# A change to a kernel

A Trainium2 kernel in raw Bass. Each change is traced through the code before it is run; then its result is given, and at the end why.

## The inputs

From the reference program:

~~~python
D_MODEL = 2048
BATCH = 1
SEQ = 256
DEPTH = 1
CHUNK = 64
Q_BLOCK = 128
MIX_WIDTH = D_MODEL
ATTN_WIDTH = MIX_WIDTH // 2
RET_WIDTH = MIX_WIDTH - ATTN_WIDTH
ATTN_HEADS = 8
HEAD_DIM = ATTN_WIDTH // ATTN_HEADS
KV_HEADS = 2
KV_WIDTH = KV_HEADS * HEAD_DIM
IDX_HEADS = 16
IDX_DIM = 64
TOPK_MAX = 256
RET_HEADS = 8
RET_DK = RET_WIDTH // RET_HEADS
RET_DV = RET_WIDTH // RET_HEADS
ROT_BASE = 10000.0
N_GROUPS = 4
EXPERTS_PER_GROUP = 8
N_EXPERTS = N_GROUPS * EXPERTS_PER_GROUP
TOP_EXPERTS = 2
EXPERT_FF = D_MODEL // 4
EPS = 1e-6
IN_SPLITS = (ATTN_WIDTH, KV_WIDTH, KV_WIDTH,
             IDX_HEADS * IDX_DIM, IDX_DIM, IDX_HEADS,
             RET_WIDTH, RET_WIDTH, RET_WIDTH, RET_WIDTH)
IN_WIDTH = sum(IN_SPLITS)
kernel_name = "hybrid_dsa_retention_hmoe"
_drawn_inputs = setup_inputs
def setup_inputs(seed: int = 0) -> dict:
    key = jax.random.key(seed)
    ks = jax.random.split(key, 16)
    f32 = jnp.float32
    def nrm(k, shape, fan_in):
        return jax.random.normal(k, shape, f32) * (fan_in ** -0.5)
    def gain(k, shape):
        return 1.0 + 0.01 * jax.random.normal(k, shape, f32)
    return {
        "x": jax.random.normal(ks[0], (BATCH, SEQ, D_MODEL), f32),
        "norm1_g": gain(ks[1], (DEPTH, D_MODEL)),
        "w_in": nrm(ks[2], (DEPTH, D_MODEL, IN_WIDTH), D_MODEL),
        "q_norm_g": gain(ks[3], (DEPTH, HEAD_DIM)),
        "k_norm_g": gain(ks[4], (DEPTH, HEAD_DIM)),
        "idx_k_ln_w": gain(ks[5], (DEPTH, IDX_DIM)),
        "idx_k_ln_b": 0.01 * jax.random.normal(ks[6], (DEPTH, IDX_DIM), f32),
        "ret_norm_g": gain(ks[7], (DEPTH, RET_WIDTH)),
        "w_out": nrm(ks[8], (DEPTH, MIX_WIDTH, D_MODEL), MIX_WIDTH),
        "norm2_g": gain(ks[9], (DEPTH, D_MODEL)),
        "w_group": nrm(ks[10], (DEPTH, D_MODEL, N_GROUPS), D_MODEL),
        "w_router": nrm(ks[11], (DEPTH, N_GROUPS, D_MODEL, EXPERTS_PER_GROUP), D_MODEL),
        "w1": nrm(ks[12], (DEPTH, N_EXPERTS, D_MODEL, EXPERT_FF), D_MODEL),
        "w3": nrm(ks[13], (DEPTH, N_EXPERTS, D_MODEL, EXPERT_FF), D_MODEL),
        "w2": nrm(ks[14], (DEPTH, N_EXPERTS, EXPERT_FF, D_MODEL), EXPERT_FF),
    }
def setup_inputs(seed=0):
    import zlib
    import numpy as np
    out = dict(_drawn_inputs(seed))
    spreads = {}
    factors = {'q_norm_g': 5.297,
     'k_norm_g': 6.074,
     'idx_k_ln_b': 4.309,
     'ret_norm_g': 4.447,
     'norm2_g': 3.047}
    for name, (base, spread) in spreads.items():
        noise = np.random.default_rng([zlib.crc32(name.encode()), seed]).standard_normal(out[name].shape)
        drawn = base * np.exp(spread * noise) if base else spread * noise
        out[name] = __import__('jax').numpy.asarray(drawn.astype(out[name].dtype))
    for name, factor in factors.items():
        out[name] = (out[name] * factor).astype(out[name].dtype)
    return out
~~~

## The kernel

This version passes the check below. Parts that the changes do not touch are left out, as marked.

~~~python
import math
from contextlib import ExitStack
import numpy as np
import concourse.bass as bass
from concourse import mybir
F32 = mybir.dt.float32
F32R = mybir.dt.float32r
I32 = mybir.dt.int32
U32 = mybir.dt.uint32
ALU = mybir.AluOpType
ACT = mybir.ActivationFunctionType
AX = mybir.AxisListType.X
P = 128
SEQ, D = 256, 2048
TH = SEQ // P
C = D // P
CHUNK = 64
HEADS, HD, KV = 8, 128, 2
IH, ID = 16, 64
TOPK = min(256, SEQ // 4)
GROUPS, PER_GROUP = 4, 8
EXPERTS, FF = 32, 512
J = FF // P
EPS = 1e-6
IN_WIDTH = 1024 + 256 + 256 + 1024 + 64 + 16 + 4 * 1024
AQ, AK, AV, IQ, IK, IW, RQ, RK, RV, RG = 0, 1024, 1280, 1536, 2560, 2624, 2640, 3664, 4688, 5712
NB = 512
IN_BLOCKS = ([(IQ, NB), (IQ + NB, 304), (IQ + NB + 304, 288)] + [(AQ, NB), (AQ + NB, NB), (AK, NB)]
             + [(RQ + i * NB, NB) for i in range(8)])
BLOCKS = len(IN_BLOCKS)
SLOTS = 32
TEAM = P // SLOTS
PAIRS = TEAM // 2
WIDE = FF // 2
TEAMS = EXPERTS // TEAM
PASSES = SEQ // SLOTS
SENT, HIDDEN, OFF = -3.0e38, -1.0e38, -1.0e30
BLOCK_UNITS = 8
UNITS_IN = BLOCK_UNITS * BLOCKS
OUT_BLOCKS = D // NB
OUT_ORDER = ([(nb, e) for half in range(2) for nb in range(2) for e in range(4 * half, 4 * half + 4)]
             + [(nb, e) for nb in range(2, OUT_BLOCKS) for e in range(BLOCK_UNITS)])
UNITS = UNITS_IN + len(OUT_ORDER)
FLAT_FREE = 65
OUT_DONE = [UNITS_IN + OUT_ORDER.index((nb, BLOCK_UNITS - 1)) + 1 for nb in range(OUT_BLOCKS)]
RAW = 4
SPLIT = 4
NARROW = UNITS - 8
X_PARTS = TH
RING, EXTRA = 8, 4
UP_CHUNKS, DOWN_CHUNKS = 4 * TEAM, 2 * TEAM
TEAM_CHUNKS = UP_CHUNKS + DOWN_CHUNKS
LAST_GROUP = TEAM_CHUNKS - TEAM
LAST_PIECES = [(0, 2, 0, 2), (0, 1, 2, 2), (1, 1, 2, 2)]
STORES = [(0, 2), (2, 1), (3, 1)]
IDENT, BEFORE, ONES, COS, SIN, REL, IOTA = 0, 128, 256, 384, 512, 640, 896
GID = IOTA + SEQ + 8
CONSTS = GID + EXPERTS
SSQ, RSTD, QKS, QKR, MU, VAR, M8, NEG, SUM, RCP, RETS, RETR, EPS_AT, SSQ2, RSTD2, SLOT_RSTD = (
    0, 2, 4, 24, 44, 48, 52, 68, 84, 100, 116, 132, 148, 150, 158, 160)
LOG_GAMMA = [math.log1p(-2.0 ** (-5 - h)) for h in range(HEADS)]
def first_slot(k):
    return (k + EXTRA) % RING
def chunk_slot(k):
    return k % RING
def first_landed(k):
    return 16 * ((k - EXTRA) // RING + 1)
FIRST_FILLS = [1 + sum(k % RING == slot for k in range(RING + EXTRA, TEAM_CHUNKS)) for slot in range(RING)]
def fills(slot):
    return 3 if slot % 2 == 0 else 1
def chunk_landed(k):
    slot = chunk_slot(k)
    before = k // RING if slot % 2 == 0 else 0
    return 16 * (FIRST_FILLS[slot] - fills(slot) + before + 1)
def build(nc, x, norm1_g, w_in, q_norm_g, k_norm_g, idx_k_ln_w, idx_k_ln_b, ret_norm_g, w_out,
          norm2_g, w_group, w_router, w1, w3, w2, consts, out):
    ctx = ExitStack()
    with ctx:
        def sb(name, shape, dt=F32):
            return ctx.enter_context(nc.sbuf_tensor(name, shape, dt))
        def sem(name):
            return ctx.enter_context(nc.semaphore(name))
        base = (nc.sbuf_base + 31) // 32 * 32
        ring = sb("ring", [P, RING, 4096])
        def under_ring(name, at, n, dt=F32, parts=P):
            return nc.alloc_sbuf_tensor_at(name, [parts, n], dt, offset=base + 4 * at)
        FLAT = TH * IN_WIDTH
# ... lines 88 to 96 left out
        W_HI, W_LO = (4096, 0), (6144, 2048)
# ... lines 98 to 114 left out
        ps = ctx.enter_context(nc.psum_tensor("ps", [P, 8, 512], F32))
        proj = flat[:, :].rearrange("p (t n) -> p t n", t=TH)
        ident = const[:, IDENT:IDENT + P]
        before = const[:, BEFORE:BEFORE + P]
# ... lines 119 to 146 left out
        def zhi(c, n=1):
            return zT_half[c // 8][:, c % 8 * SEQ:(c % 8 + n) * SEQ]
        def zlo(c, n=1):
            return zT_half[c // 8][:, 2048 + c % 8 * SEQ:2048 + (c % 8 + n) * SEQ]
        def x2_block(th, nb):
            return xs[:, th, nb * NB:(nb + 1) * NB].rearrange("p (i c) -> p c i", c=C)
        def z_block(th, nb):
            return z[:, th, :].rearrange("p (c i) -> p c i", c=C)[:, :, nb * 32:nb * 32 + 32]
        def mixedT(c, n=1):
            base = (IN_WIDTH if c >= 4 else 0) + (c % 4) * SEQ
            return flat[:, base:base + n * SEQ]
        stage_g = half_buf[:, 1024:1088]
        stage_r = half_buf[:, 1088:1600].rearrange("p (g n) -> p g n", g=GROUPS)
        GATES = EXPERTS + GROUPS
# ... lines 161 to 180 left out
        def hm_lhsT(m, j):
            at = SLOTS * (2 * (m % 2) + j // 2)
            return hm_T[:, 2 * (m // 2) + j % 2, at:at + SLOTS]
# ... lines 184 to 192 left out
        landed = [sem(f"landed{i}") for i in range(RING)]
        x_in = [sem(f"x_in{i}") for i in range(X_PARTS)]
        ident_in, const_in, g1_in, gains_in = sem("ident_in"), sem("const_in"), sem("g1_in"), sem("gains_in")
        g_turned, g_ready = sem("g_turned"), sem("g_ready")
# ... lines 197 to 203 left out
        z_turned = sem("z_turned")
        zT_hi_done, zT_lo_done = sem("zT_hi_done"), sem("zT_lo_done")
        zT_by_act, zT_by_dve = sem("zT_by_act"), sem("zT_by_dve")
        warmed, ssq_done, root_done, rstd_ready = sem("warmed"), sem("ssq_done"), sem("root_done"), sem("rstd_ready")
# ... lines 208 to 235 left out
        def s(*us):
            return [("s", u, "dve") for u in us]
        def a(kind, *what):
            return [(kind, w, "act") for w in what]
# ... lines 240 to 250 left out
        def freed(n):
            who = uses[n][2]
            signal = {"act": act_freed, "dve": dve_freed, "inner": inner_ready}[who]
            return signal, sum(1 for w in uses[:n + 1] if w[2] == who)
        def bank(kind, what):
            return ps[:, 4 + number[(kind, what)] % 4, :]
        def zT_part(nb, th):
            return zT[:, nb % 2, :, th * P:(th + 1) * P]
        def block_cols(pos):
            return IN_BLOCKS[pos]
        def unit(u):
            if u >= UNITS_IN:
                nb, e = OUT_ORDER[u - UNITS_IN]
                return BLOCKS + nb, (2 * e, 2 * e + 1), NB
            pos, e = u // BLOCK_UNITS, u % BLOCK_UNITS
            return pos, (2 * e, 2 * e + 1), block_cols(pos)[1]
        def split_slot(u):
            return u % SPLIT if u < NARROW else u % 2
        def split(part, u):
            at = part[split_slot(u) // 2] + split_slot(u) % 2 * 1024
            return w_split[:, at:at + 2 * unit(u)[2]]
        def raw(u):
            n = 2 * unit(u)[2]
            at = u // 2 % RAW * 2048 + u % 2 * n
            return raw_buf[:, at:at + n]
        def width(th):
            return (th + 1) * P
        block = ctx.enter_context(nc.Block())
        @block.sync
        def _(sp):
            def load_x(th):
                sp.dma_start(xs[:, th, :], x_t[:, th, :]).then_inc(x_in[th], 16)
            sp.dma_start(ident, consts[:, IDENT:IDENT + P]).then_inc(ident_in, 16)
            load_x(0)
            load_x(1)
            def load(k, number, dst=None, signal=None):
                if k < UP_CHUNKS:
                    pair, up, half, m = k // 8, k // 4 % 2, k // 2 % 2, k % 2
                    expert = bass.ds(number * TEAM + 2 * pair + m, 1)
                    src = (w3_v if up else w1_v)[expert, :, half * 4096:(half + 1) * 4096]
                else:
                    half, m = (k - UP_CHUNKS) // TEAM, k % TEAM
                    src = w2_v[bass.ds(number * TEAM + m, 1), half]
                if dst is None:
                    dst, signal = ring[:, chunk_slot(k), :], landed[chunk_slot(k)]
                sp.dma_start(dst, src.rearrange("o p n -> (o p) n")).then_inc(signal, 16)
            def load_matrix(k, number):
                pair, up, m = k // 8, k // 4 % 2, k // 2 % 2
                src = (w3_v if up else w1_v)[bass.ds(number * TEAM + 2 * pair + m, 1)]
                slot = chunk_slot(k)
                sp.dma_start(ring[:, slot:slot + 2, :].rearrange("p a n -> p (a n)"),
                             src.rearrange("o p n -> (o p) n")).then_inc(landed[slot], 16)
            def load_first(k):
                if k < RING:
                    load(k, 0, ring[:, first_slot(k), :], landed[first_slot(k)])
                else:
                    load(k, 0, extra[k - RING][:, 0:4096], extra_landed[k - RING])
# ... lines 308 to 346 left out
            def matrices(it, number):
                for k in range(0, UP_CHUNKS, 2):
                    sp.wait_ge(ring_used, it * TEAM_CHUNKS + (k + 1 - RING + 1))
                    load_matrix(k, number)
            def team(it, number):
                matrices(it, number)
                for k in range(UP_CHUNKS, TEAM_CHUNKS):
                    sp.wait_ge(ring_used, it * TEAM_CHUNKS + (k - RING + 1))
                    load(k, number)
# ... lines 356 to 373 left out
            def load_residual_place(cols):
                src = w1_v[2, :, 0:4096].rearrange("p (t n) -> p t n", t=TH)
                sp.dma_start(xs[:, :, cols], src[:, :, cols]).then_inc(extra_landed[0], 16)
# ... lines 377 to 449 left out
        def _(act):
            def norm_root(dst, src, n, signal):
                nc.scalar.activation(dst, src, ACT.Sqrt, bias=st[:, EPS_AT:EPS_AT + 1], scale=1.0 / n).then_inc(signal, 1)
# ... lines 453 to 458 left out
            def round_z(k):
                act.wait_ge(z_turned, k + 1)
                for c in (2 * k, 2 * k + 1):
                    nc.scalar.activation(zhi(c), ps[:, k, c % 2 * 256:(c % 2 + 1) * 256],
                                         ACT.Copy, scale=g_col[:, c:c + 1]).then_inc(zT_hi_done, 1)
            def square_x(th):
                nc.scalar.activation((half_buf, idx_buf)[th][:, :], xs[:, th, :], ACT.Square,
                                     accum_out=st[:, SSQ + th:SSQ + th + 1]).then_inc(ssq_done, 1)
            def round_unit(u):
                if u == 0:
                    act.wait_ge(raw_first, 16)
                else:
                    act.wait_ge(raw_landed[u // 2 % RAW], 16 * (u // 2 // RAW + 1))
                if u >= NARROW + 2:
                    act.wait_ge(unit_used, u - 1)
                elif u >= SPLIT:
                    act.wait_ge(unit_used, u - SPLIT + 1)
                nc.scalar.copy(split(W_HI, u), raw(u)).then_inc(hi_done, 1)
            def evacuate(pos):
                col, n = block_cols(pos)
                act.wait_ge(unit_used, BLOCK_UNITS * (pos + 1))
                for th in range(TH):
                    nc.scalar.activation(proj[:, th, col:col + n], ps[:, 2 * (pos % 2) + th, 0:n],
                                         ACT.Silu if col >= RG else ACT.Copy,
                                         scale=st[:, RSTD + th:RSTD + th + 1]).then_inc(evacuated, 1)
            def take(kind, what, dst, extra=None, func=None):
                act.wait_ge(bank_full, number[(kind, what)] + 1)
                if extra is not None:
                    act.wait_ge(*extra)
                src = bank(kind, what)
                src = src[:, 0:dst.shape[-1]] if len(dst.shape) == 2 else src
                if func is None:
                    nc.scalar.copy(dst, src).then_inc(act_freed, 1)
                else:
                    nc.scalar.activation(dst, src, func).then_inc(act_freed, 1)
            def flat2(ap):
                return ap.rearrange("p c t -> p (c t)")
            dots = [(th, jj, par) for th, jn in ((0, 2), (1, 4)) for jj in range(jn) for par in range(2)]
            def relus(*ns):
                for n in ns:
                    take("dots", dots[n], relu[:, n % 4, :], (relu_read, n - 3) if n >= 4 else None, ACT.Relu)
            def exps(*us):
                for u in us:
                    th = units[u][0]
                    act.wait_ge(scored, u + 1)
                    for b in range(2):
                        p_u = prob[:, u % 4, b, 0:width(th)]
                        last = nc.scalar.activation(p_u, p_u, ACT.Exp, bias=st[:, NEG + 2 * u + b:NEG + 2 * u + b + 1],
                                                    accum_out=st[:, SUM + 2 * u + b:SUM + 2 * u + b + 1])
                    last.then_inc(exp_done, 1)
            def take_pt(*us):
                for u in us:
                    if u >= 2:
                        act.wait_ge(bank_full, number[("o", u - 2)] + 1)
                    take("pt", u, p_t[u % 2][:, 0:2 * width(units[u][0])])
            def take_o(*us):
                for u in us:
                    th, pr = units[u]
                    act.wait_ge(bank_full, number[("o", u)] + 1)
                    nc.scalar.copy(mixedT(2 * pr, 2).rearrange("p (h t) -> p h t", h=2)[:, :, th * P:(th + 1) * P],
                                   bank("o", u)[:, 0:2 * P].rearrange("p (h t) -> p h t", h=2)).then_inc(act_freed, 1)
            def decays(*hs):
                for hh in hs:
                    if hh >= 4:
                        act.wait_ge(inner_ready, hh - 3)
                    nc.scalar.activation(decay[:, hh % 4, :], const[:, REL:REL + 256], ACT.Exp,
                                         scale=LOG_GAMMA[hh]).then_inc(decay_ready, 1)
            def square_x2(nb):
                for th in range(TH):
                    act.wait_ge(x2_done, 2 * nb + th + 1)
                    i = 2 * nb + th
                    at = nb % 2 * 1024 if nb < OUT_BLOCKS - 1 else 0
                    nc.scalar.activation(half_buf[:, at:at + NB], xs[:, th, nb * NB:(nb + 1) * NB], ACT.Square,
                                         accum_out=st[:, SSQ2 + i:SSQ2 + i + 1]).then_inc(ssq_done, 1)
                    act.wait_ge(ssq_done, TH + i + 1)
            def copy_zT(nb):
                for th in range(TH):
                    act.wait_ge(z_turned, 8 + 2 * nb + th + 1)
                    nc.scalar.copy(zT_part(nb, th), ps[:, 6 + th, :].rearrange("p (c t) -> p c t", c=4)).then_inc(zT_copied, 1)
            round_z(0)
            for u in range(UNITS):
# ... lines 540 to 542 left out
                if u in (5, 6):
                    for i in range(X_PARTS):
                        act.wait_ge(x_in[i], 16)
                    square_x(u - 5)
                if u == 7:
# ... lines 548 to 622 left out
                                             ACT.Square).then_inc(ret_read, 1)
                        nc.scalar.copy(proj[:, :, RQ + col:RQ + col + 2 * HD].rearrange("p t (h d) -> p h t d", h=2),
                                       o).then_inc(act_freed, 1)
                if u == UNITS_IN - 1:
                    for i in range(4):
                        act.wait_ge(act_freed, freed(number[("o", 7)])[1])
                        act.wait_ge(unit_used, UNITS_IN - 4)
                        nc.scalar.copy(zhi(2 * i, 2), mixedT(2 * i, 2)).then_inc(mix_hi, 1)
                if u == 113:
                    act.wait_ge(ret_ssq, 2)
                    norm_root(st[:, RETR:RETR + 16], st[:, RETS:RETS + 16], HD, ret_root)
                if u == 120:
                    for k in range(4):
                        act.wait_ge(bank_full, number[("rt", k)] + 1)
                        for h in (2 * k, 2 * k + 1):
                            c = HEADS + h
                            nc.scalar.activation(zhi(c), bank("rt", k)[:, h % 2 * 256:(h % 2 + 1) * 256],
                                                 ACT.Copy, scale=gr_col[:, h:h + 1]).then_inc(rt_hi, 1)
                for nb in range(OUT_BLOCKS - 1):
                    if u == OUT_DONE[nb] + 4 and nb < OUT_BLOCKS - 2:
                        square_x2(nb)
                    if u == OUT_DONE[nb] + 6:
                        copy_zT(nb)
            copy_zT(OUT_BLOCKS - 1)
            square_x2(OUT_BLOCKS - 2)
            square_x2(OUT_BLOCKS - 1)
            nc.scalar.activation(st[:, RSTD:RSTD + 1], st[:, EPS_AT:EPS_AT + 1], ACT.Sqrt).then_inc(warmed, 1)
            act.wait_ge(rstd_ready, 2)
            norm_root(st[:, RSTD2:RSTD2 + TH], st[:, RSTD2:RSTD2 + TH], D, root_done)
            def gathered(g, js=range(4)):
                for j in js:
                    act.wait_ge(gather_done, g * 4 + (j + 1))
                    for cc in range(4):
                        c = 4 * j + cc
                        last = nc.scalar.activation(h_e[:, c, :], ps[:, 2 + j % 2, cc * P:(cc + 1) * P], ACT.Copy,
                                                    scale=g2_col[:, c:c + 1])
                    last.then_inc(h_e_ready, 1)
            act.wait_ge(g2_in, 32)
            gathered(0, (0, 1))
            act.wait_ge(bias_ready, TH)
            for th in range(TH):
                nc.scalar.activation(g_exp[:, th, :], g_in[:, th, :], ACT.Exp, bias=small[:, th, 0:1],
                                     accum_out=small[:, th, 1:2]).then_inc(g_expd, 1)
            for th in range(TH):
                nc.scalar.activation(small[:, th, 3:4], top8[:, th, 1, 1:2], ACT.Exp, bias=small[:, th, 2:3],
                                     scale=st[:, RSTD2 + th:RSTD2 + th + 1]).then_inc(e_expd, 1)
            gathered(0, (2, 3))
            def slot_rstd(it):
                act.wait_ge(gather_done, it * 4 + 4)
                nc.scalar.copy(st[:, SLOT_RSTD:SLOT_RSTD + PAIRS], ps[:, 7, 0:PAIRS]).then_inc(slot_rstd_ready, 1)
            slot_rstd(0)
            def activate(it):
                act.wait_ge(slot_rstd_ready, it + 1)
                act.wait_ge(ring_used, it * TEAM_CHUNKS + UP_CHUNKS)
                for a in range(PAIRS):
                    cols = slice(a * WIDE, (a + 1) * WIDE)
                    nc.scalar.activation(e_sb[:, cols], ps[:, 0, cols], ACT.Silu,
                                         scale=st[:, SLOT_RSTD + a:SLOT_RSTD + a + 1]).then_inc(silu_done, 1)
            def turned(it, more=True):
                act.wait_ge(hm_turned, it + 1)
                if more:
                    slot_rstd(it + 1)
                nc.scalar.copy(hm_T.rearrange("p j s -> p (j s)"), ps[:, 2, :]).then_inc(hm_T_ready, 1)
                act.wait_ge(gate_turned, it + 2)
                nc.scalar.copy(gate_T, ps[:, 3, 0:2 * P]).then_inc(gate_T_ready, 1)
            def team(it):
                activate(it)
                gathered(it + 1)
                turned(it)
                act.wait_ge(ring_used, it * TEAM_CHUNKS + TEAM_CHUNKS)
                for n in range(4):
                    nc.scalar.copy(y_sb[:, n * NB:(n + 1) * NB], ps[:, 4 + n, :]).then_inc(y_ready, 1)
            def last_team(it):
                activate(it)
                turned(it, more=False)
                for n in range(4):
                    act.wait_ge(y_whole, n + 1)
                    nc.scalar.copy(y_sb[:, n * NB:(n + 1) * NB], ps[:, 4 + n, :]).then_inc(y_ready, 1)
            with act.Fori(0, TEAMS - 1) as it:
                team(it)
            act.wait_ge(flag_ready, 1)
            over = act.value_load(flag[0:1, 0:1], min_val=0, max_val=1)
            with act.If(over > 0):
                with act.Fori(TEAMS - 1, PASSES * TEAMS - 1) as it:
                    team(it)
                last_team(PASSES * TEAMS - 1)
            with act.Else():
                last_team(TEAMS - 1)
        @block.vector
        def _(v):
            order = [0]
            def ordered(ins):
                order[0] += 1
                ins.then_inc(dve_order, 1)
                v.wait_ge(dve_order, order[0])
            V = nc.vector
            V.memset(half_buf[:, 0:NB], 1.0).then_inc(ones_set, 1)
            V.memset(st[:, EPS_AT:EPS_AT + 1], EPS).then_inc(eps_set, 1)
            v.wait_ge(g_ready, 1)
            def rest_z(k):
                v.wait_ge(zT_hi_done, 2 * k + 2)
                for c in (2 * k, 2 * k + 1):
                    V.scalar_tensor_tensor(zlo(c), ps[:, k, c % 2 * 256:(c % 2 + 1) * 256],
                                           g_col[:, c:c + 1], zhi(c).bitcast(F32), ALU.mult, ALU.subtract).then_inc(zT_lo_done, 1)
            def rest_unit(u):
                v.wait_ge(hi_done, u + 1)
                V.tensor_tensor(split(W_LO, u), raw(u), split(W_HI, u).bitcast(F32), ALU.subtract).then_inc(lo_done, 1)
            ik = proj[:, :, IK:IK + ID]
            iw = proj[:, :, IW:IW + IH]
            heads = HEADS + KV
            def centre_ik():
                v.wait_ge(evacuated, 6)
                ordered(V.tensor_reduce(st[:, MU:MU + 2], ik, AX, ALU.add))
                ordered(V.tensor_scalar(st[:, MU:MU + 2], st[:, MU:MU + 2], 1.0 / ID, None, ALU.mult))
                ordered(V.tensor_tensor(ik, ik, st[:, MU:MU + 2].unsqueeze(2).broadcast_to([P, TH, ID]), ALU.subtract))
                sq_i = sq[:, 0, 0:TH * ID].rearrange("p (t d) -> p t d", t=TH)
                ordered(V.tensor_tensor(sq_i, ik, ik, ALU.mult))
                V.tensor_reduce(st[:, MU + 2:MU + 4], sq_i, AX, ALU.add).then_inc(ik_var, 1)
                v.wait_ge(ik_var, 1)
                ordered(V.tensor_scalar(iw, iw, IH ** -0.5 * ID ** -0.5, None, ALU.mult))
            def finish_ik():
                v.wait_ge(ik_root, 1)
                v.wait_ge(gains_in, 64)
                ordered(V.reciprocal(st[:, VAR:VAR + 2], st[:, VAR:VAR + 2]))
                for th in range(TH):
                    ordered(V.scalar_tensor_tensor(ik[:, th], ik[:, th], st[:, VAR + th:VAR + th + 1], ln_w,
                                                   ALU.mult, ALU.mult))
                    V.tensor_tensor(ik_dup[:, th, 0:ID], ik[:, th], ln_b, ALU.add)
                    V.tensor_tensor(ik_dup[:, th, ID:2 * ID], ik[:, th], ln_b, ALU.add).then_inc(index_ready, 1)
                ordered(V.memset(score, 0.0))
            def qk_squares(th):
                v.wait_ge(qk_squared, th + 1)
                V.tensor_reduce(st[:, QKS + heads * th:QKS + heads * (th + 1)],
                                sq[:, th, :].rearrange("p (h d) -> p h d", d=HD), AX, ALU.add).then_inc(qk_ssq, 1)
            def qk_scale(th):
                if th == 0:
                    v.wait_ge(qk_root, 1)
                    ordered(V.reciprocal(st[:, QKR:QKR + 20], st[:, QKR:QKR + 20]))
                part = proj[:, th, AQ:AV].rearrange("p (h d) -> p h d", d=HD)
                r = st[:, QKR + heads * th:QKR + heads * (th + 1)]
                V.tensor_tensor(part, part, r.unsqueeze(2).broadcast_to([P, heads, HD]), ALU.mult).then_inc(qk_scaled, 1)
            dots = [(th, jj, par) for th, jn in ((0, 2), (1, 4)) for jj in range(jn) for par in range(2)]
            def index_scores(*ns):
                for n in ns:
                    th, jj, par = dots[n]
                    w, per = width(th), NB // width(th)
                    v.wait_ge(act_freed, freed(number[("dots", dots[n])])[1])
                    for i in range(per):
                        head = 2 * (per * jj + i) + par
                        ins = V.scalar_tensor_tensor(score[:, th, 0:w], relu[:, n % 4, i * w:(i + 1) * w],
                                                     proj[:, th, IW + head:IW + head + 1], score[:, th, 0:w],
                                                     ALU.mult, ALU.add)
                        if i < per - 1:
                            ordered(ins)
                    ins.then_inc(relu_read, 1)
                    v.wait_ge(relu_read, n + 1)
            def hide():
                for th in range(TH):
                    w = width(th)
                    last = V.memset(score[0:CHUNK, th, w - CHUNK:w], HIDDEN)
                ordered(last)
            def choose(rounds):
                for _ in range(rounds):
                    for th in range(TH):
                        last = V.max(st[:, M8 + 8 * th:M8 + 8 * th + 8], score[:, th, 0:width(th)])
                    ordered(last)
                    for th in range(TH):
                        sc = score[:, th, 0:width(th)]
                        last = V.match_replace(sc, st[:, M8 + 8 * th:M8 + 8 * th + 8], sc, SENT)
                    ordered(last)
            def mask():
                for th in range(TH):
                    w = width(th)
                    last = V.tensor_scalar(bias[:, th, 0:w], score[:, th, 0:w], SENT, OFF, ALU.is_gt, ALU.mult)
                ordered(last)
            def scores(*us):
                for u in us:
                    th = units[u][0]
                    w = width(th)
                    v.wait_ge(bank_full, number[("s", u)] + 1)
                    if u >= 4:
                        v.wait_ge(bank_full, number[("pt", u - 4)] + 1)
                    p_u = prob[:, u % 4, :, 0:w]
                    V.scalar_tensor_tensor(p_u, bank("s", u).rearrange("p (h s) -> p h s", h=2)[:, :, 0:w], HD ** -0.5,
                                           bias[:, th, 0:w].unsqueeze(1).broadcast_to([P, 2, w]),
                                           ALU.mult, ALU.add).then_inc(dve_freed, 1)
                    v.wait_ge(dve_freed, freed(number[("s", u)])[1])
                    m = st[:, NEG + 2 * u:NEG + 2 * u + 2]
                    ordered(V.tensor_reduce(m, p_u, AX, ALU.max))
                    V.tensor_scalar(m, m, -1.0, None, ALU.mult).then_inc(scored, 1)
            def probs(*us):
                for u in us:
                    w = width(units[u][0])
                    v.wait_ge(exp_done, u + 1)
                    r = st[:, RCP + 2 * u:RCP + 2 * u + 2]
                    ordered(V.reciprocal(r, st[:, SUM + 2 * u:SUM + 2 * u + 2]))
                    p_u = prob[:, u % 4, :, 0:w]
                    V.tensor_tensor(p_u, p_u, r.unsqueeze(2).broadcast_to([P, 2, w]), ALU.mult).then_inc(prob_ready, 1)
            def inners(*hs):
                for hh in hs:
                    v.wait_ge(decay_ready, hh + 1)
                    v.wait_ge(bank_full, number[("rs", hh)] + 1)
                    b = bank("rs", hh)
                    V.scalar_tensor_tensor(inner[:, hh, 0:256], b[:, 0:256], HD ** -0.5, decay[:, hh % 4, 0:256],
                                           ALU.mult, ALU.mult)
                    V.scalar_tensor_tensor(inner[:, hh, 256:384], b[:, 256:384], HD ** -0.5,
                                           decay[:, hh % 4, 0:128], ALU.mult, ALU.mult).then_inc(inner_ready, 1)
            ret = proj[:, :, RQ:RQ + 1024]
            rg = proj[:, :, RG:RG + 1024]
            def ret_squares(th):
                v.wait_ge(ret_read, 4)
                V.tensor_reduce(st[:, RETS + 8 * th:RETS + 8 * th + 8], sq_r[:, th, :].rearrange("p (h d) -> p h d", d=HD),
                                AX, ALU.add).then_inc(ret_ssq, 1)
            def ret_scale(th):
                if th == 0:
                    v.wait_ge(ret_root, 1)
                    ordered(V.reciprocal(st[:, RETR:RETR + 16], st[:, RETR:RETR + 16]))
                    v.wait_ge(act_freed, freed(number[("ro", 3)])[1])
                r4 = ret[:, th].rearrange("p (h d) -> p h d", d=HD)
                ordered(V.tensor_tensor(r4, r4, st[:, RETR + 8 * th:RETR + 8 * th + 8].unsqueeze(2).broadcast_to([P, HEADS, HD]),
                                        ALU.mult))
            def ret_gate(th):
                v.wait_ge(evacuated, TH * BLOCKS)
                V.tensor_tensor(ret[:, th], ret[:, th], rg[:, th], ALU.mult).then_inc(ret_ready, 1)
            def rest_mixed(i):
                v.wait_ge(mix_hi, i + 1)
                V.tensor_tensor(zlo(2 * i, 2), mixedT(2 * i, 2), zhi(2 * i, 2).bitcast(F32),
                                ALU.subtract).then_inc(mix_lo, 1)
            def rest_rt(k):
                v.wait_ge(rt_hi, 2 * k + 2)
                for h in (2 * k, 2 * k + 1):
                    c = HEADS + h
                    last = V.scalar_tensor_tensor(zlo(c), bank("rt", k)[:, h % 2 * 256:(h % 2 + 1) * 256],
                                                  gr_col[:, h:h + 1], zhi(c).bitcast(F32), ALU.mult, ALU.subtract)
                last.then_inc(dve_freed, 1)
            def add_mixed(nb, th):
                xo = xs[:, th, nb * NB:(nb + 1) * NB]
                V.tensor_tensor(xo, xo, ps[:, 2 * (nb % 2) + th, :], ALU.add).then_inc(x2_done, 1)
# ... lines 861 to 949 left out
            def mark(ins):
                order[0] += 1
                ins.then_inc(dve_order, 1)
                return order[0]
            def top(th, a, src):
                n = mark(V.max(top8[:, th, a, :], src))
                v.wait_ge(dve_order, n)
                seen[th] = mark(V.max_index(idx8[:, th, a, :], top8[:, th, a, :], src))
            def top_index(th, a):
                v.wait_ge(dve_order, seen[th])
                seen[th] = mark(V.tensor_copy(idxf[:, th, a, 0:2], idx8[:, th, a, 0:2]))
            def mask_groups(th):
                v.wait_ge(dve_order, seen[th])
                seen[th] = mark(V.tensor_scalar(em[:, th, :], gid, idxf[:, th, 0, 0:1], OFF, ALU.not_equal, ALU.mult))
            def masked_logits(th):
                v.wait_ge(dve_order, seen[th])
                seen[th] = mark(V.tensor_tensor(em[:, th, :], em[:, th, :], ps[:, 4 + th, 0:EXPERTS], ALU.add))
            def group_logits(th):
                v.wait_ge(logits_done, th + 1)
                return ps[:, 4 + th, EXPERTS:EXPERTS + 8]
            def expert_logits(th):
                v.wait_ge(dve_order, seen[th])
                return em[:, th, :]
# ... lines 973 to 995 left out
            def slots(src, g):
                pass_, number = (g >> 3) & (PASSES - 1), g & (TEAMS - 1)
                it = iota1[:, bass.ds(pass_ * SLOTS, SLOTS)].unsqueeze(1).unsqueeze(1).broadcast_to([P, TH, TEAM, SLOTS])
                col = src[:, :, bass.ds(number * TEAM, TEAM)].unsqueeze(3).broadcast_to([P, TH, TEAM, SLOTS])
                return it, col
            def pick_tokens(g):
                it, col = slots(posm, g)
                V.tensor_tensor(pick_p, col, it, ALU.is_equal).then_inc(pick_ready, 1)
            pick_tokens(0)
            v.wait_ge(root_done, 2)
            V.reciprocal(st[:, RSTD2:RSTD2 + TH], st[:, RSTD2:RSTD2 + TH]).then_inc(rstd_ready, 1)
            v.wait_ge(rstd_ready, 3)
            for th in range(TH):
                V.tensor_scalar(g_in[:, th, :], ps[:, 4 + th, EXPERTS:GATES], r2[th], None, ALU.mult)
                V.tensor_scalar(small[:, th, 0:1], top8[:, th, 0, 0:1], -1.0, r2[th], ALU.mult, ALU.mult)
                V.tensor_scalar(small[:, th, 2:3], top8[:, th, 1, 0:1], -1.0, r2[th], ALU.mult, ALU.mult).then_inc(bias_ready, 1)
            v.wait_ge(totals_done, 1)
            ordered(V.tensor_reduce(small[:, 0, 7:8], ps[:, 6, 0:EXPERTS], AX, ALU.max))
            V.tensor_scalar(flag[:, :], small[:, 0, 7:8], float(SLOTS), None, ALU.is_gt).then_inc(flag_ready, 1)
            v.wait_ge(g_expd, 2)
            v.wait_ge(e_expd, 2)
            ordered(V.tensor_scalar(small[:, :, 4:5], small[:, :, 3:4], 1.0, None, ALU.add))
            ordered(V.tensor_tensor(small[:, :, 4:5], small[:, :, 4:5], small[:, :, 1:2], ALU.mult))
            ordered(V.reciprocal(small[:, :, 5:6], small[:, :, 4:5]))
            ordered(V.tensor_tensor(small[:, :, 6:7], small[:, :, 5:6], small[:, :, 3:4], ALU.mult))
            for th in range(TH):
                n = mark(V.tensor_scalar(comb[:, th, :], oh[:, th, 0, :], small[:, th, 5:6], None, ALU.mult))
            v.wait_ge(dve_order, n)
            for th in range(TH):
                n = mark(V.scalar_tensor_tensor(comb[:, th, :], oh[:, th, 1, :], small[:, th, 6:7], comb[:, th, :],
                                                ALU.mult, ALU.add))
            v.wait_ge(dve_order, n)
            v.sem_inc(added, 16)
            v.sem_inc(scattered, 8)
            v.sem_inc(y_ready, 4)
            v.sem_inc(gate_turned, 1)
            v.sem_inc(gate_T_ready, 1)
            def team(it, more=True, scattering=True):
                v.wait_ge(gate_turned, it + 1)
                i, col = slots(posm, it)
                V.tensor_tensor(gate_p, col, i, ALU.is_equal).then_inc(pick_step, 1)
                v.wait_ge(pick_step, it + 1)
                V.tensor_tensor(gate_p, gate_p, slots(comb, it)[1], ALU.mult).then_inc(gate_ready, 1)
                v.wait_ge(gather_done, it * 4 + 4)
                if more:
                    pick_tokens(it + 1)
                if scattering:
                    add_scattered(it)
                for a in range(PAIRS):
                    cols = slice(a * WIDE, (a + 1) * WIDE)
                    v.wait_ge(silu_done, it * PAIRS + (a + 1))
                    last = V.scalar_tensor_tensor(hm[:, cols].rearrange("p (s q) -> p s q", s=2),
                                                  ps[:, 1, cols].rearrange("p (q s) -> p s q", s=2),
                                                  st[:, SLOT_RSTD + a:SLOT_RSTD + a + 1],
                                                  e_sb[:, cols].rearrange("p (q s) -> p s q", s=2), ALU.mult, ALU.mult)
                last.then_inc(hm_ready, 1)
            def add_scattered(it):
                for s in range(8):
                    v.wait_ge(scattered, it * 8 + (s + 1))
                    th, n = s // 4, s % 4
                    xo = xs[:, th, n * NB:(n + 1) * NB]
                    V.tensor_tensor(xo, xo, ps[:, 3 - s % 2, :], ALU.add).then_inc(added, 1)
            def last_team(it):
                team(it, more=False)
                for s in range(8):
                    v.wait_ge(scattered, it * 8 + (8 + s + 1))
                    n, th = s // TH, s % TH
                    xo = xs[:, th, n * NB:(n + 1) * NB]
                    V.tensor_tensor(xo, xo, ps[:, 3 - s % 2, :], ALU.add).then_inc(added, 1)
            team(0, scattering=False)
            v.wait_ge(acc_ready, 2 * OUT_BLOCKS)
            with v.Fori(1, TEAMS - 1) as it:
                team(it)
            v.wait_ge(flag_ready, 1)
            over = v.value_load(flag[0:1, 0:1], min_val=0, max_val=1)
            with v.If(over > 0):
                with v.Fori(TEAMS - 1, PASSES * TEAMS - 1) as it:
                    team(it)
                last_team(PASSES * TEAMS - 1)
            with v.Else():
                last_team(TEAMS - 1)
        @block.tensor
        def _(pe):
            mm = nc.tensor.matmul
            def turn_x(k, th):
                if k == 7 and th == 0:
                    pe.wait_ge(g_ready, 1)
                for cc in range(2):
                    c = 2 * k + cc
                    last = nc.tensor.transpose(ps[:, k, (2 * cc + th) * P:(2 * cc + th + 1) * P],
                                               xs[:, th, c * P:(c + 1) * P], ident)
                if th == TH - 1:
                    last.then_inc(z_turned, 1)
            pe.wait_ge(ones_set, 1)
            for n in (NB, NB, NB // 2):
                mm(ps[:, 6, 0:n], half_buf[:, 0:P], half_buf[:, 0:n], start=True, stop=True)
            pe.wait_ge(ident_in, 16)
            pe.wait_ge(x_in[0], 16)
            for k in range(7):
                turn_x(k, 0)
            pe.wait_ge(g1_in, 16)
            nc.tensor.transpose(ps[:, 7, 0:C], g_rows[:, :], const[0:C, IDENT:IDENT + C]).then_inc(g_turned, 1)
            turn_x(7, 0)
            pe.wait_ge(x_in[1], 16)
            for k in range(8):
                turn_x(k, 1)
            def project_first():
                n = unit(0)[2]
                wh, wl = ([split(w, 0)[:, c * n:(c + 1) * n] for c in range(2)] for w in (W_HI, W_LO))
                part = [(c, th, slice(th * P, (th + 1) * P)) for c in range(2) for th in range(TH)]
                pe.wait_ge(zT_lo_done, 4)
                pe.wait_ge(hi_done, 1)
                for c, th, t in part:
                    mm(ps[:, th, 0:n], zhi(c)[:, t], wh[c], start=(c == 0), stop=False)
                for c, th, t in part:
                    mm(ps[:, th, 0:n], zlo(c)[:, t], wh[c], start=False, stop=False)
                pe.wait_ge(lo_done, 1)
                for c, th, t in part:
                    last = mm(ps[:, th, 0:n], zhi(c)[:, t], wl[c], start=False, stop=False)
                last.then_inc(unit_used, 1)
            def project(u):
                pos, chunks, n = unit(u)
                if pos == 0:
                    pe.wait_ge(zT_lo_done, max(4, 2 * u + 2))
                elif u % BLOCK_UNITS == 0:
                    if 1 < pos < BLOCKS:
                        pe.wait_ge(evacuated, TH * (pos - 1))
                if u >= UNITS_IN:
                    nb = pos - BLOCKS
                    if chunks[0] == 0:
                        if nb < 2:
                            pe.wait_ge(evacuated, TH * (pos - 1))
                        else:
                            pe.wait_ge(x2_done, 2 * (nb - 1))
                    if chunks[0] < HEADS:
                        pe.wait_ge(mix_lo, chunks[0] // 2 + 1)
                    else:
                        k = (chunks[0] - HEADS) // 2
                        pe.wait_ge(*freed(number[("rt", k)]))
                pe.wait_ge(lo_done, u + 1)
                order = [(c, th) for c in chunks for th in range(TH)]
                if u == UNITS - 1:
                    order = [(c, th) for th in range(TH) for c in chunks]
                for c, th in order:
                    i = c - chunks[0]
                    wh = split(W_HI, u)[:, i * n:(i + 1) * n]
                    wl = split(W_LO, u)[:, i * n:(i + 1) * n]
                    b = ps[:, 2 * (pos % 2) + th, 0:n]
                    t = slice(th * P, (th + 1) * P)
                    mm(b, zhi(c)[:, t], wh, start=(c == 0), stop=False)
                    mm(b, zhi(c)[:, t], wl, start=False, stop=False)
                    last = mm(b, zlo(c)[:, t], wh, start=False, stop=(c == C - 1))
                    if u == UNITS - 1 and (c, th) == (C - 1, 0):
                        last.then_inc(first_half_done, 1)
                last.then_inc(unit_used, 1)
            def fill(kind, what):
                n = number[(kind, what)]
                if n >= 4:
                    pe.wait_ge(*freed(n - 4))
                return ps[:, 4 + n % 4, :]
            def turn(kind, what, pieces):
                b = fill(kind, what)
                for i, piece in enumerate(pieces):
                    n = piece.shape[0]
                    last = nc.tensor.transpose(b[:, i * n:(i + 1) * n], piece, const[0:n, IDENT:IDENT + n])
                last.then_inc(bank_full, 1)
            def head_pair(part, k):
                return [proj[:, th, part + hh * HD:part + (hh + 1) * HD] for hh in (2 * k, 2 * k + 1) for th in range(TH)]
            def dots(th, *jjs):
                w = width(th)
                per = NB // w
                for jj in jjs:
                    pe.wait_ge(*freed(number[("iq", (per * jj + per - 1) // 2)]))
                    banks = [fill("dots", (th, jj, par)) for par in range(2)]
                    for i in range(per):
                        for par in range(2):
                            rows = slice(ID * par, ID * par + ID)
                            last = mm(banks[par][:, i * w:(i + 1) * w], iqT[rows, per * jj + i, th * P:(th + 1) * P],
                                      ikT[rows, 0:w], start=True, stop=True)
                    last.then_inc(bank_full, 2)
            def scores(*us):
                for u in us:
                    th, pr = units[u]
                    pe.wait_ge(*freed(number[("aq", pr)]))
                    b = fill("s", u)
                    for k in range(2):
                        last = mm(b[:, k * 256:k * 256 + width(th)], aqT[:, 2 * pr + k, th * P:(th + 1) * P],
                                  akT[:, pr // 2, 0:width(th)], start=True, stop=True)
                    last.then_inc(bank_full, 1)
            def turn_probs(*us):
                for u in us:
                    th = units[u][0]
                    b = fill("pt", u)
                    pe.wait_ge(prob_ready, u + 1)
                    for k in range(2):
                        for sh in range(th + 1):
                            i = k * (th + 1) + sh
                            last = nc.tensor.transpose(b[:, i * P:(i + 1) * P], prob[:, u % 4, k, sh * P:(sh + 1) * P], ident)
                    last.then_inc(bank_full, 1)
            def attend(*us):
                for u in us:
                    th, pr = units[u]
                    b = fill("o", u)
                    pe.wait_ge(*freed(number[("pt", u)]))
                    for k in range(2):
                        for sh in range(th + 1):
                            i = k * (th + 1) + sh
                            last = mm(b[:, k * P:(k + 1) * P], proj[:, sh, AV + (pr // 2) * HD:AV + (pr // 2 + 1) * HD],
                                      p_t[u % 2][:, i * P:(i + 1) * P], start=(sh == 0), stop=(sh == th))
                    last.then_inc(bank_full, 1)
            def ret_scores(*hs):
                for hh in hs:
                    b = fill("rs", hh)
                    mm(b[:, 0:256], rkT[:, hh, 0:P], rqT[:, hh, :], start=True, stop=True)
                    mm(b[:, 256:384], rkT[:, hh, P:2 * P], rqT[:, hh, P:2 * P], start=True, stop=True).then_inc(bank_full, 1)
            def retain(*ks):
                for k in ks:
                    b = fill("ro", k)
                    pe.wait_ge(inner_ready, 2 * k + 2)
                    for i in range(2):
                        s_h = inner[:, 2 * k + i, :]
                        rv = [proj[:, th, RV + (2 * k + i) * HD:RV + (2 * k + i + 1) * HD] for th in range(TH)]
                        mm(b[:, i * 256:i * 256 + P], s_h[:, 0:P], rv[0], start=True, stop=True)
                        mm(b[:, i * 256 + P:i * 256 + 2 * P], s_h[:, P:2 * P], rv[0], start=True, stop=False)
                        last = mm(b[:, i * 256 + P:i * 256 + 2 * P], s_h[:, 2 * P:3 * P], rv[1], start=False, stop=True)
                    last.then_inc(bank_full, 1)
            def turn_z2(nb):
                for th in range(TH):
                    pe.wait_ge(x2_done, 2 * nb + th + 1)
                    if nb:
                        pe.wait_ge(zT_copied, 2 * nb - 1 + th)
                    for cc in range(4):
                        rows = xs[:, th, nb * NB:(nb + 1) * NB].rearrange("p (q c) -> p c q", c=4)[:, cc, :]
                        last = nc.tensor.transpose(ps[:, 6 + th, cc * P:(cc + 1) * P], rows, ident)
                    last.then_inc(z_turned, 1)
            def gates(c):
                c0, part = gates_parts[c >= gates_parts[1][0]]
                return part[:, c - c0, :]
            def logits(nb):
                for th in range(TH):
                    pe.wait_ge(zT_copied, 2 * nb + th + 1)
                    if nb == 0:
                        pe.wait_ge(router_laid, 1)
                    for cc in range(4):
                        c = 4 * nb + cc
                        last = mm(ps[:, 4 + th, 0:GATES], zT[:, nb % 2, cc, th * P:(th + 1) * P], gates(c),
                                  start=(c == 0), stop=(c == C - 1))
                    if nb == OUT_BLOCKS - 1:
                        last.then_inc(logits_done, 1)
# ... lines 1245 to 1316 left out
            def unused(n):
                mm(ps[:, 0, 0:n], ident, const[:, 0:n], start=True, stop=True)
# ... lines 1319 to 1343 left out
            def scatter(it):
                pe.wait_ge(y_ready, it * 4 + 4)
                pe.wait_ge(gate_T_ready, it + 1)
                for s in range(8):
                    if s >= 2:
                        pe.wait_ge(added, it * 8 + (8 + s - 1))
                    th, n = s // 4, s % 4
                    mm(ps[:, 3 - s % 2, :], gate_T[:, th * P:(th + 1) * P], y_sb[:, n * NB:(n + 1) * NB],
                       start=True, stop=True).then_inc(scattered, 1)
            def landed_first(k):
                if k < RING:
                    pe.wait_ge(landed[first_slot(k)], 16)
                    return ring[:, first_slot(k), :]
                if k < RING + EXTRA:
                    pe.wait_ge(extra_landed[k - RING], 32 if k == RING else 16)
                    return extra[k - RING][:, 0:4096]
                pe.wait_ge(landed[chunk_slot(k)], first_landed(k))
                return ring[:, chunk_slot(k), :]
            def landed_now(it, k):
                pe.wait_ge(landed[chunk_slot(k)], it * (16 * fills(chunk_slot(k))) + chunk_landed(k))
                return ring[:, chunk_slot(k), :]
# ... lines 1365 to 1386 left out
            def ups(it):
                for up_ in range(2):
                    for half in range(2):
                        up(it, 0, up_, half)
                scatter(it)
                for up_ in range(2):
                    for half in range(2):
                        up(it, 1, up_, half)
            def turn_hm(it):
                pe.wait_ge(hm_ready, it + 1)
                for j in range(J):
                    last = nc.tensor.transpose(ps[:, 2, j * P:(j + 1) * P], hm[:, j * P:(j + 1) * P], ident)
                last.then_inc(hm_turned, 1)
            def turn_gate(it):
                pe.wait_ge(gate_ready, it + 1)
                for th in range(TH):
                    last = nc.tensor.transpose(ps[:, 3, th * P:(th + 1) * P],
                                               gate_p[:, th].rearrange("p e s -> p (e s)"), ident)
                last.then_inc(gate_turned, 1)
            def down(it, halves, here=None):
                for half in halves:
                    ks = [UP_CHUNKS + TEAM * half + m for m in range(TEAM)]
                    w = [here(k) if here else landed_now(it, k) for k in ks]
                    for j in (2 * half, 2 * half + 1):
                        for n in range(4):
                            for m in range(TEAM):
                                part = slice(SLOTS * m, SLOTS * (m + 1))
                                last = mm(ps[part, 4 + n, :], hm_lhsT(m, j),
                                          w[m][:, j % 2 * D + n * NB:j % 2 * D + (n + 1) * NB],
                                          start=(j == 0), stop=(j == J - 1))
                    last.then_inc(ring_used, TEAM)
# ... lines 1418 to 1431 left out
            def team(it):
                ups(it)
                pe.wait_ge(added, it * 8 + 16)
                between(it)
            def between(it, here=None):
                pe.wait_ge(pick_ready, it + 2)
                for j in range(4):
                    pe.wait_ge(h_e_ready, it * 4 + (j + 3))
                    gather(it + 1, j)
                pe.wait_ge(h_e_ready, it * 4 + 7)
                turn_hm(it)
                pe.wait_ge(h_e_ready, it * 4 + 8)
                turn_gate(it)
                pe.wait_ge(hm_T_ready, it + 1)
                down(it, range(2), here)
# ... lines 1447 to 1466 left out
                def scatter_block(n):
                    pe.wait_ge(y_ready, it * 4 + (4 + n + 1))
                    for th in range(TH):
                        s = TH * n + th
                        if s >= 2:
                            pe.wait_ge(added, it * 8 + (16 + s - 1))
                        mm(ps[:, 3 - s % 2, :], gate_T[:, th * P:(th + 1) * P], y_sb[:, n * NB:(n + 1) * NB],
                           start=True, stop=True).then_inc(scattered, 1)
# ... lines 1475 to 1509 left out
NAMES = ["x", "norm1_g", "w_in", "q_norm_g", "k_norm_g", "idx_k_ln_w", "idx_k_ln_b", "ret_norm_g", "w_out",
         "norm2_g", "w_group", "w_router", "w1", "w3", "w2"]
def kernel(**inputs):
    import concourse.bacc as bacc
    from concourse.bass_utils import run_bass_kernel_spmd
    nc = bacc.Bacc("TRN2", target_bir_lowering=False, num_devices=1, dynamic_dma_scratch_size=128)
    arrays = {f"{name}_dram": np.ascontiguousarray(inputs[name]) for name in NAMES}
    arrays["consts_dram"] = constants()
    args = [nc.dram_tensor(name, a.shape, F32, kind="ExternalInput").ap() for name, a in arrays.items()]
    out = nc.dram_tensor("out_dram", [1, SEQ, D], F32, kind="ExternalOutput").ap()
    build(nc, *args, out)
    r = run_bass_kernel_spmd(nc, [arrays], core_ids=[0])
    return r.results[0]["out_dram"]
~~~

## The check

Each version is built for the chip and then run in the instruction-level simulator with its race detector on. The run must end, and the outputs must be finite and agree with the reference within bounds. A version can fail by a data race, a semaphore race, a deadlock, NaN or inf, wrong values, a read of memory that it has not written, or a refusal by the build. The simulator fills memory that was never written with NaN and refuses most reads of bytes that still belong to an earlier tile.

## Change 1, to the kernel above

~~~diff
--- before.py
+++ after.py
@@ -720,8 +720,8 @@
             V.memset(st[:, EPS_AT:EPS_AT + 1], EPS).then_inc(eps_set, 1)
             v.wait_ge(g_ready, 1)
             def rest_z(k):
-                v.wait_ge(zT_hi_done, 2 * k + 2)
                 for c in (2 * k, 2 * k + 1):
+                    v.wait_ge(zT_hi_done, c + 1)
                     V.scalar_tensor_tensor(zlo(c), ps[:, k, c % 2 * 256:(c % 2 + 1) * 256],
                                            g_col[:, c:c + 1], zhi(c).bitcast(F32), ALU.mult, ALU.subtract).then_inc(zT_lo_done, 1)
             def rest_unit(u):
@@ -1095,10 +1095,11 @@
                 turn_x(k, 0)
             pe.wait_ge(g1_in, 16)
             nc.tensor.transpose(ps[:, 7, 0:C], g_rows[:, :], const[0:C, IDENT:IDENT + C]).then_inc(g_turned, 1)
+            pe.wait_ge(x_in[1], 16)
+            for k in range(7):
+                turn_x(k, 1)
             turn_x(7, 0)
-            pe.wait_ge(x_in[1], 16)
-            for k in range(8):
-                turn_x(k, 1)
+            turn_x(7, 1)
             def project_first():
                 n = unit(0)[2]
                 wh, wl = ([split(w, 0)[:, c * n:(c + 1) * n] for c in range(2)] for w in (W_HI, W_LO))
~~~

### Trace

1. The hunks:
 - `rest_z(k)` on Vector: the single wait `zT_hi_done >= 2k+2` becomes `zT_hi_done >= c + 1` before each of the two chunks. It touches PSUM bank k, `zhi(c)`, `zlo(c)`, `g_col`, `zT_lo_done`.
 - The Tensor prologue: `x_in[1]` and `turn_x(0..6, 1)` now come before `turn_x(7, 0)`, and `turn_x(7, 1)` is last. It touches banks 0..7, `z_turned`, `g_ready`, `xs`.

2. Semaphore counts of hunk 1. ScalarE runs `for c in (2 * k, 2 * k + 1)` and ends each chunk with `.then_inc(zT_hi_done, 1)`.
 - For k=0: c=0 gives 1, c=1 gives 2. For k=3: c=6 gives 7, c=7 gives 8. For k=7: c=15 gives 16.
 - One engine issues these increments in chunk order, so `c + 1` names chunk c alone. `zhi(c)` is complete before Vector reads it, and ScalarE's next output is `zhi(c+1)`, a disjoint 256 columns.
 - The values are sound.

3. Which PSUM bank is each engine in after the earlier wake-up? ScalarE reads `ps[:, k, c % 2 * 256:(c % 2 + 1) * 256]`; Vector reads the same expression.
 - Take k=0. ScalarE completes c=0 and goes to c=1, reading bank 0 columns 256:512. `zT_hi_done` is 1, so Vector starts c=0, reading bank 0 columns 0:256.
 - Nothing in `round_z` waits for `zT_lo_done` between its two chunks, and Vector no longer waits for 2. The two reads share bank 0 on all four quadrants with no order between them.
 - The Trainium skill's PSUM page says two different engines in one bank and quadrant collide, ScalarE read against VectorE read included, even at disjoint columns; the error is raised and readers mostly get wrong data.
 - The old wait for 2k+2 put ScalarE out of bank k first. The pattern recurs for k=3 (count 7) and k=7 (count 15). The column split does not save it: a PSUM bank conflict.

4. Does Vector's second chunk conflict? At c=1 it waits for 2, when ScalarE has finished bank 0 and moves to bank 1. That half closes; only each first chunk is exposed.

5. Hunk 2, the transposes. `turn_x(k, 1)` reads `xs[:, 1, ...]` after `pe.wait_ge(x_in[1], 16)`, so the load has landed. Bank 7 first holds the transposed gains; `turn_x(7, 0)` still begins with `pe.wait_ge(g_ready, 1)`, so they are read before it overwrites them. `z_turned` still counts k=0..7 in order, since the increment is on `th == TH - 1`. Each half of bank k is written before its increment.

6. What did the old position of the `g_ready` wait also order? Before, `turn_x(7, 0)` and its wait preceded `turn_x(0, 1)`, so `z_turned >= 1` implied `g_ready >= 1`. Now `z_turned` can reach 7 before that wait.
 - ScalarE's `round_z(0)` waits only `act.wait_ge(z_turned, k + 1)` and then uses `scale=g_col[:, c:c + 1]`.
 - Who writes `g_col`? The gains lie in PSUM, which GpSimd and DMA cannot read; Vector's printed opening does two memsets and then waits for `g_ready`, so the writer is on ScalarE, before `round_z(0)`.
 - Those lines of the Scalar block are left out, so whether a wait on its own `g_ready` follows the write is not known. Without one, `g_col` is read as a scale operand by the engine that wrote it with no completion wait; the Trainium skill's VectorE page notes that a `[P,1]` operand so produced can be read stale.
 - Vector itself is covered by `v.wait_ge(g_ready, 1)`. This stays a possible second race.

7. Can it hang? `g_ready` depends on `g_turned`, issued before the moved transposes. In the old order `z_turned >= 1` could come only after `g_ready`, so ScalarE's gain copy must already precede `round_z(0)`. No cycle results.

8. Does Tensor overwrite a bank still being read? `project_first` waits `zT_lo_done >= 4`, i.e. Vector chunks 0..3, each of which waited for its ScalarE chunk. Banks 0 and 1 are finished before the first product.

9. Weighing. The shared-bank reads of step 3 are unordered for every k, starting with bank 0 at the beginning of the run; the lost ordering on `g_col` is a possible race that may be met even sooner. Both are of one kind. Counts, shapes and progress hold. What remains open is whether the race detector treats two reads of one bank as a conflict, and what the unprinted ScalarE opening waits on. The forecast is a data race, most firmly the bank conflict between ScalarE and Vector.

Verdict before the run: it fails with a data race (chance of passing: 17 in 100).

### Result

The version failed with a data race.

~~~text
PsumBankConflict: PSUM bank conflict (core 0): DVE READ(ps) and the earlier Activation READ(ps) both use PSUM bank 0, partitions 0-31, and nothing orders them: the earlier instruction is Activation instruction #5 and engine DVE is only synchronized with Activation instructions through #4.
Prior Instruction I-836 : ACT Activation out=[dt.float32r@zT_half0_54_set+256:[[4096, 128], [1, 256]]] in=[dt.float32@ps_set+256:[[4096, 128], [1, 256]], 0, dt.float32@g_col_set+1:[[16, 128], [1, 1]], 0] func=ActivationFunctionType.Copy  update:S[zT_hi_done]++1
Current Instruction I-1780 : DVE TensorScalarPtr wait:S[zT_hi_done]>=1 out=[dt.float32r@zT_half0_54_set+2048:[[4096, 128], [1, 256]]] in=[dt.float32@ps_set:[[4096, 128], [1, 256]], dt.float32@g_col_set:[[16, 128], [1, 1]], dt.float32@zT_half0_54_set:[[4096, 128], [1, 256]]] op0=AluOpType.mult reverse0=False op1=AluOpType.subtract reverse1=False apply_transpose=False is_tensor_scalar_addr=False is_scalar_tensor_tensor=True is_tensor_tensor_scan=False negate_second_output=False  update:S[zT_lo_done]++1
~~~

## Why change 1 failed

Another version passed the same check. Against the failing version:

~~~diff
--- before.py
+++ after.py
@@ -720,8 +720,8 @@
             V.memset(st[:, EPS_AT:EPS_AT + 1], EPS).then_inc(eps_set, 1)
             v.wait_ge(g_ready, 1)
             def rest_z(k):
+                v.wait_ge(zT_hi_done, 2 * k + 2)
                 for c in (2 * k, 2 * k + 1):
-                    v.wait_ge(zT_hi_done, c + 1)
                     V.scalar_tensor_tensor(zlo(c), ps[:, k, c % 2 * 256:(c % 2 + 1) * 256],
                                            g_col[:, c:c + 1], zhi(c).bitcast(F32), ALU.mult, ALU.subtract).then_inc(zT_lo_done, 1)
             def rest_unit(u):
~~~

The cause is that Vector can start on a PSUM bank while ScalarE may still be reading it. `round_z(k)` issues two Activations on `ps[:, k, ...]`, columns 0:256 and then 256:512, each adding one to `zT_hi_done`.

With `v.wait_ge(zT_hi_done, c + 1)`, Vector's c=0 instruction needs only 1, which ScalarE's c=0 supplies. ScalarE's c=1 reads bank 0 from column 256, and nothing orders it with Vector's read from column 0. The message names this pair: I-836 is Activation #5 and I-1780 waits for `S[zT_hi_done]>=1`, which orders DVE only through #4. The per-chunk wait leaves the same gap for the first chunk of every later k, unless another wait in the left-out Vector lines that call `rest_z` closes it; the message shows only k=0.

The deciding rule comes from the Trainium skill's PSUM page and agrees with the message: two engines may not be in one bank and quadrant at once, reads against reads and disjoint columns included.

The repair puts back `v.wait_ge(zT_hi_done, 2 * k + 2)` before the loop. For k=0 it waits for 2, so both ScalarE reads of the bank are done. That is a cure.

A chip can be harmed too: by that page overlapping reads raise `PSUM_COLLISION` and mostly return wrong data. Whether the two overlap in a given run depends on timing; not run on a chip.

The trace in hindsight. The forecast was right, and by the real cause. Step 3 decided it, with bank 0, count 1 and columns 0:256 against 256:512, as in the message. The counts of step 2 recount correctly, and 16 is the last value. The claims of steps 3 and 9 that the reads are unordered for every k go beyond the printed lines: the Vector lines that call `rest_z` are left out, and the message shows only bank 0.

Step 6's "the writer is on ScalarE" and step 7's "must already precede" are inferred from printed lines, since the Scalar lines they speak of are left out. The possible `g_col` race from the moved transposes would also be in the passing version, which keeps that order and passes the check; the simulator found no fault in it. Step 9's doubt, whether two reads of one bank count as a conflict, is settled by the message: they do.

To carry over. When a wait that covers several pieces of a PSUM bank is split into one wait per piece, check whether the producing engine is still reading other columns of that same bank, because reads by two engines in one bank and quadrant must be ordered.
